# A change to a kernel

A Trainium2 kernel in raw Bass. Each change is traced through the code before it is run; then its result is given, and at the end why.

## The inputs

From the reference program:

~~~python
D_MODEL = 1024
BATCH = 1
SEQ = 256
DEPTH = 2
GRID_W = 64
CTX_LEN = 256
N_MIXERS = 4
DIFF_MIXER = 0
NA_MIXER = 1
GQA_MIXER = 2
CONV_MIXER = 3
HEAD_DIM = 64
ATTN_SCALE = HEAD_DIM ** -0.5
DIFF_HEADS = D_MODEL // (2 * HEAD_DIM)
NA_HEADS = D_MODEL // HEAD_DIM
NA_WR = 8
NA_WC = 16
NA_QC = 16
NA_KC = NA_QC + NA_WC
GQA_Q_HEADS = D_MODEL // HEAD_DIM
GQA_KV_HEADS = 4
GQA_GROUP = GQA_Q_HEADS // GQA_KV_HEADS
ROPE_THETA = 10000.0
Q_BLOCK = 128
CONV_WIDTH = 3
N_EXPERTS = 16
N_GROUPS = 4
GROUP_SIZE = N_EXPERTS // N_GROUPS
GROUP_SCORE_TOPK = 2
TOPK_GROUPS = 1
TOP_K = 2
EXPERT_FF = 512
NORM_EPS = 1e-6
NEG_INF = -1e30
kernel_name = 'hybrid_interleaved_diffusion_trunk_shared_router_moe'
_drawn_inputs = setup_inputs
def setup_inputs(seed: int = 0) -> dict:
    key = jax.random.key(seed)
    keys = iter(jax.random.split(key, 64))
    def nrm(shape, scale):
        return jax.random.normal(next(keys), shape, jnp.float32) * scale
    def gain(shape):
        return 1.0 + nrm(shape, 0.02)
    n_a, n_b, n_c, n_d = (len(range(m, DEPTH, N_MIXERS)) for m in range(N_MIXERS))
    d = D_MODEL
    fan = d ** -0.5
    return {
        'x': nrm((BATCH, SEQ, d), 1.0),
        'c': nrm((BATCH, d), 1.0),
        'ctx': nrm((BATCH, CTX_LEN, d), 1.0),
        'c_ctx': nrm((d,), 1.0),
        'ada_w': nrm((DEPTH, d, 6 * d), 0.5 * fan),
        'ada_b': nrm((DEPTH, 6 * d), 0.02),
        'norm1_g': gain((DEPTH, d)),
        'norm2_g': gain((DEPTH, d)),
        'final_norm_g': gain((d,)),
        'diff_w_qkv': nrm((n_a, d, 3 * d), fan),
        'diff_w_o': nrm((n_a, d, d), fan),
        'diff_lambda_q1': nrm((n_a, HEAD_DIM), 0.1),
        'diff_lambda_k1': nrm((n_a, HEAD_DIM), 0.1),
        'diff_lambda_q2': nrm((n_a, HEAD_DIM), 0.1),
        'diff_lambda_k2': nrm((n_a, HEAD_DIM), 0.1),
        'diff_subln_g': gain((n_a, 2 * HEAD_DIM)),
        'na_w_qkv': nrm((n_b, d, 3 * d), fan),
        'na_w_o': nrm((n_b, d, d), fan),
        'na_rpb': nrm((n_b, NA_HEADS, 2 * NA_WR - 1, 2 * NA_WC - 1), 0.1),
        'gqa_w_qkv': nrm((n_c, d, (GQA_Q_HEADS + 2 * GQA_KV_HEADS) * HEAD_DIM), fan),
        'gqa_w_o': nrm((n_c, GQA_Q_HEADS * HEAD_DIM, d), fan),
        'gqa_q_norm_g': gain((n_c, HEAD_DIM)),
        'gqa_k_norm_g': gain((n_c, HEAD_DIM)),
        'conv_w_in': nrm((n_d, d, 3 * d), fan),
        'conv_w': nrm((n_d, CONV_WIDTH, d), CONV_WIDTH ** -0.5),
        'conv_w_out': nrm((n_d, d, d), fan),
        'router_w': nrm((d, N_EXPERTS), fan),
        'router_bias': nrm((N_EXPERTS,), 0.01),
        'moe_w_gate': nrm((DEPTH, N_EXPERTS, d, EXPERT_FF), fan),
        'moe_w_up': nrm((DEPTH, N_EXPERTS, d, EXPERT_FF), fan),
        'moe_w_down': nrm((DEPTH, N_EXPERTS, EXPERT_FF, d), EXPERT_FF ** -0.5),
    }
def setup_inputs(seed=0):
    import zlib
    import numpy as np
    out = dict(_drawn_inputs(seed))
    spreads = {}
    factors = {'final_norm_g': 9.164, 'diff_subln_g': 3.757, 'na_rpb': 25.848}
    for name, (base, spread) in spreads.items():
        noise = np.random.default_rng([zlib.crc32(name.encode()), seed]).standard_normal(out[name].shape)
        drawn = base * np.exp(spread * noise) if base else spread * noise
        out[name] = jnp.asarray(drawn.astype(out[name].dtype))
    for name, factor in factors.items():
        out[name] = (out[name] * factor).astype(out[name].dtype)
    return out
~~~

## The kernel

This version passes the check below. Parts that the changes do not touch are left out, as marked.

~~~python
import math
from contextlib import ExitStack
import numpy as np
import concourse.bass as bass
from concourse import mybir
F32 = mybir.dt.float32
F32R = mybir.dt.float32r
I32 = mybir.dt.int32
ALU = mybir.AluOpType
ACT = mybir.ActivationFunctionType
X_AXIS = mybir.AxisListType.X
P = 128
D = 1024
KC = D // P
SEQ = 256
CTX = 256
LAYERS = 2
TILES = (SEQ + CTX) // P
CTX_TILES = CTX // P
GRID_W = 64
GRID_H = SEQ // GRID_W
HD = 64
SCALE = HD ** -0.5
EPS = 1e-6
DIFF_HEADS = D // (2 * HD)
NA_HEADS = D // HD
NA_WR, NA_WC = 8, 16
# ... lines 28 to 30 left out
N_EXP, N_GRP = 16, 4
# ... lines 32 to 36 left out
SLOTS = 32
GROUPS = P // SLOTS
MAX_BLOCKS = N_EXP + (2 * (SEQ + CTX) - N_EXP) // SLOTS
BLK_COLS = MAX_BLOCKS + 3
ROUND = 1.5 * 2.0 ** 23
SET_KB = (0, 48, 96)
H_KB, R_KB, ARENA_KB = 144, 160, 184
TILES_OF = [list(range(TILES)), list(range(CTX_TILES, TILES))]
# ... lines 45 to 54 left out
def constants():
# ... lines 56 to 73 left out
    row, col = (tok // GRID_W).astype(np.float32), (tok % GRID_W).astype(np.float32)
# ... lines 75 to 80 left out
    valid = (keys >= c0) & (keys < c0 + NA_WC)
# ... lines 82 to 84 left out
def build_trunk(nc, x, c, ctx, c_ctx, ada_w, ada_b, norm1_g, norm2_g, final_norm_g, diff_w_qkv, diff_w_o,
# ... lines 86 to 88 left out
    with ExitStack() as stack:
        def sb(name, shape, dt=F32):
            return stack.enter_context(nc.sbuf_tensor(name, shape, dt))
        def sem(name):
            return stack.enter_context(nc.semaphore(name))
# ... lines 94 to 111 left out
        ao = over("ao", SET_KB[2] + 32, [P, TILES, D])
# ... lines 113 to 117 left out
        bias = over("bias", R_KB, [P, NA_HEADS, 6, GRID_W])
# ... lines 119 to 121 left out
        resid = sb("resid", [P, TILES, D])
# ... lines 123 to 131 left out
        stat = sb("stat", [P, 4, 4 * DIFF_HEADS])
# ... lines 133 to 141 left out
        ps = stack.enter_context(nc.psum_tensor("ps", [P, 8, 512], F32))
# ... lines 143 to 145 left out
        lam_products = small_in[:, 4 * P:4 * P + 2 * HD].rearrange("p (a b) -> p a b", b=HD)
        def tm(l, t):
            if l == 0:
                return tm_all[:, t]
# ... lines 150 to 157 stand in the diff
        NORM_AT = {"1 of 0": 0, "sub": TILES, "2 of 0": TILES + 1, "1 of 1": 2 * TILES + 1, "2 of 1": 3 * TILES + 1}
        def norm_step(name):
            return NORM_AT[name] + 1
        def squares(name):
            return {"1 of 0": 1, "2 of 0": TILES + 1, "1 of 1": 3 * TILES + 1, "2 of 1": 4 * TILES + 1}[name]
        FG = FF // GROUPS
        DG = D // GROUPS
        def moe_part(at, n):
            return moe[:, at:at + n]
        rt = moe_part(0, 1024).rearrange("p (i w) -> p i w", w=TILES * N_EXP)
        oh_slot = moe_part(1024, 2 * TILES * SLOTS).rearrange("p (q s) -> p q s", s=SLOTS)
        oh_blk = moe_part(1280, 2 * TILES * BLK_COLS).rearrange("p (q s) -> p q s", s=BLK_COLS)
        ones = moe_part(2080, P)
        blk_none = moe_part(1024, DG)
        blk_in = [moe_part(2208 + b * DG, DG) for b in range(2)]
        blk_inT = moe_part(2720, DG).rearrange("p (k s) -> p k s", s=SLOTS)
        blk_silu, blk_act = moe_part(2976, FG), moe_part(3104, FG)
        blk_actT = moe_part(3232, FG).rearrange("p (k s) -> p k s", s=SLOTS)
        blk_out = [moe_part(3360 + b * DG, DG) for b in range(2)]
# ... lines 177 to 180 left out
        def const(name, n=None):
            lo, hi = CONST_AT[name]
            return cst[:, lo:hi]
        ident = const("ident")
# ... lines 185 to 191 left out
        s_bias_done = sem("bias_masked")
# ... lines 193 to 207 left out
        s_rows = sem("rows_loaded")
# ... lines 209 to 233 left out
        s_wm = [sem(f"wo_products_{l}") for l in range(LAYERS)]
        s_we = [sem(f"wo_added_{l}") for l in range(LAYERS)]
        s_h = [sem(f"h2_ready_{l}") for l in range(LAYERS)]
        s_hst = [sem(f"h2_stored_{l}") for l in range(LAYERS)]
# ... lines 238 to 245 stand in the diff
        s_rk = [sem(f"ranks_{l}") for l in range(LAYERS)]
        s_oh = [sem(f"slot_marks_{l}") for l in range(LAYERS)]
        s_tab = [sem(f"slot_table_{l}") for l in range(LAYERS)]
        s_idx = [sem(f"plan_ready_{l}") for l in range(LAYERS)]
# ... lines 250 to 257 left out
        m_ix = [sem(f"block_indices_{l}") for l in range(LAYERS)]
# ... lines 259 to 277 left out
        for l in range(LAYERS):
            groups = (range(6), (2, 3, 4, 5, 0, 1))[l]
            jobs = [(g, t) for g in groups for t in (TILES_OF[l] if g < 2 else range(TILES))]
# ... lines 281 to 288 left out
            def add_qkv(g, slot):
                last = max(n for n, (gg, _) in enumerate(jobs) if gg == g)
# ... lines 291 to 334 left out
        def split_weights(eng, l, p, half):
# ... lines 336 to 340 left out
            if eng is nc.scalar:
# ... lines 342 to 347 left out
                eng.copy(high, strip(l, st)[:, ks]).then_inc(s_whi, 1)
# ... lines 349 to 352 left out
        def split_inputs(eng, l, s, half):
            ks, cols = slice(half * KC // 2, (half + 1) * KC // 2), slice(s * CTX, s * CTX + (CTX, SEQ)[s])
            number = sum(HALF_INPUTS[:l]) + 2 * s + half
            if eng is nc.scalar:
                for copied in (s_heA, s_heD):
                    eng.wait_ge(copied[l], s * KC // 2 + (half + 1) * KC // 4)
                eng.copy(x_high[:, ks, cols], hT[:, ks, cols]).then_inc(s_xhi, 1)
# ... lines 360 to 364 left out
        def stream_in(eng, l, s):
            for half in range(2):
                j = 2 * half + (eng is nc.vector)
                eng.wait_ge(s_ht[l][s], j + 1)
                for c in range(2):
# ... lines 370 to 372 left out
                    shift, scale = mod[:, l, k, s:s + 1], mod[:, l, KC + k, s:s + 1]
                    if eng is nc.scalar:
                        eng.activation(dst, src, ACT.Identity, bias=shift, scale=scale).then_inc(s_heA[l], 1)
                    else:
                        eng.tensor_scalar(dst, src, scale, shift, ALU.mult, ALU.add).then_inc(s_heD[l], 1)
# ... lines 378 to 400 left out
        NT = [len(t) for t in TILES_OF]
        HALF = D // 2
        def scaled(l, m):
            return sum(NT[:l]) + m + 1
# ... lines 405 to 408 left out
        def _(sp):
# ... lines 410 to 428 left out
            sp.dma_start(resid[:, 0:CTX_TILES], ctx.rearrange("a (t p) d -> p (a t) d", p=P)).then_inc(s_x, 16)
            sp.dma_start(resid[:, CTX_TILES:TILES], x.rearrange("a (t p) d -> p (a t) d", p=P)).then_inc(s_x, 16)
            for j in range(2, ADA_QKV + 1):
                load_strip(0, j)
            for i, v in enumerate((diff_lambda_q1, diff_lambda_k1, diff_lambda_q2, diff_lambda_k2)):
# ... lines 434 to 436 left out
            def load_rows(l, targets):
                for i, piece, s in targets:
                    src = bass.AP(mod_dram[l], (piece * KC * 2 + s) * P, [[0, P], [2 * P, KC], [1, P]])
                    sp.dma_start(rows[:, i].rearrange("p (k n) -> p k n", n=P), src).then_inc(s_rows, 16)
# ... lines 441 to 458 left out
            def later_expert(l, e, which):
                blocks = sp.value_load(plan[0:1, bass.ds(e - 2, 1)], min_val=1, max_val=MAX_BLOCKS)
                for w, used in enumerate((m_gu, m_gu, m_dn)):
# ... lines 462 to 464 left out
            def load_experts(l):
# ... lines 466 to 468 left out
                for w, used, value in ((0, s_wm, 2 * NT[l] - 1), (1, s_wm, 2 * NT[l])):
                    sp.wait_ge(used[l], value)
                    expert_weights(l, w, 2, 2)
                if l == 0:
# ... lines 473 to 479 stand in the diff
                    for which in range(3):
                        later_expert(l, 3 * i + 3 + which, which)
                later_expert(l, N_EXP - 1, 0)
                return (sp.value_load(plan[0:1, N_EXP - 1:N_EXP], min_val=1, max_val=MAX_BLOCKS),
                        sp.value_load(plan[0:1, N_EXP + 1:], min_val=N_EXP // 2, max_val=(MAX_BLOCKS + 1) // 2))
            def load_expert_rows(l, pairs):
# ... lines 486 to 488 left out
                for m, t in enumerate(TILES_OF[l]):
# ... lines 490 to 500 left out
            for j, used in enumerate((m_gu, m_gu, m_dn)):
# ... lines 502 to 504 left out
            sp.wait_ge(s_cb[0], NT[0])
            for par in range(2):
                for h in range(NA_HEADS):
                    src = bass.AP(na_rpb.tensor, h * RPB_H * RPB_W + (NA_WR - 1 - 2 - par) * RPB_W + NA_WC - GRID_W,
                                  [[1, GRID_W], [RPB_W, 6], [1, GRID_W]])
                    sp.dma_start(bias[par * GRID_W:(par + 1) * GRID_W, h], src).then_inc(s_bias, 16)
# ... lines 511 to 519 left out
            load_rows(1, [(i, piece, 1) for i, piece in enumerate((2, 3, 4, 5))])
# ... lines 521 to 523 left out
            for m, t in enumerate(TILES_OF[1]):
                sp.wait_ge(s_fin, m + 1)
                sp.dma_start(out[0, m * P:(m + 1) * P, :], heads_out(1, t)).then_inc(s_out, 16)
            sp.wait_ge(s_out, 16 * NT[1])
        @block.gpsimd
        def _(pool):
            def in_turn():
                pool.sem_inc(s_turn, 1)
            fills = [0]
            def fill(dst, value):
                fills[0] += 1
                pool.memset(dst, value).then_inc(s_set, 1)
# ... lines 536 to 553 stand in the diff
                def gather(b, idx=None):
                    idx = gather_idx[:, b:b + 1] if idx is None else idx
                    pool.indirect_dma_start(blk_in[b], None, h_rows, bass.IndirectOffsetOnAxis(ap=idx, axis=0),
                                            bounds_check=last_row, oob_is_err=False).then_inc(m_ga[l][b], 16)
                def scatter(b, src):
# ... lines 559 to 561 left out
                pool.wait_ge(s_hst[l], 16 * NT[l])
                for b in range(2):
                    gather(b, slot_idx[:, b:b + 1])
                pool.memset(blk_none, 0.0).then_inc(m_ix[l], 1)
                pool.wait_ge(m_ix[l], 2)
                pool.tensor_copy(scatter_idx[:, 1:2], slot_idx[:, 2 * BLK_COLS - 1:2 * BLK_COLS]).then_inc(m_ix[l], 1)
                pool.tensor_copy(scatter_idx[:, 0:1], slot_idx[:, 2 * BLK_COLS - 1:2 * BLK_COLS]).then_inc(m_ix[l], 1)
                pool.wait_ge(m_ix[l], 4)
# ... lines 570 to 576 left out
                for b in range(2):
                    pool.wait_ge(m_xt[l], b + 1)
                    pool.tensor_copy(gather_idx[:, b:b + 1], slot_idx[:, b + 2:b + 3]).then_inc(m_ix[l], 1)
                    pool.wait_ge(m_ix[l], b + 5)
                    in_turn()
                    gather(b)
                with pool.Fori(1, pairs) as j:
                    for b in range(2):
                        pool.wait_ge(m_xt[l], 2 * j + b + 1)
                        in_turn()
                        pool.tensor_copy(gather_idx[:, b:b + 1], slot_idx[:, bass.ds(2 * j + b + 2, 1)]).then_inc(m_ix[l], 1)
                        pool.wait_ge(m_ix[l], 4 * j + 2 * b + 3)
# ... lines 589 to 592 left out
                        pool.tensor_copy(scatter_idx[:, b:b + 1], slot_idx[:, bass.ds(2 * j + b + BLK_COLS - 2, 1)]) \
                            .then_inc(m_ix[l], 1)
                        pool.wait_ge(m_ix[l], 4 * j + 2 * b + 4)
# ... lines 596 to 599 left out
                for b in range(2):
                    pool.wait_ge(m_sc[l][b], pairs * 16 + 16 * b)
                    in_turn()
                    pool.tensor_copy(scatter_idx[:, b:b + 1], slot_idx[:, bass.ds(2 * pairs + b + BLK_COLS - 2, 1)]) \
                        .then_inc(m_ix[l], 1)
                    pool.wait_ge(m_ix[l], 4 * pairs + b + 3)
                    in_turn()
                    pool.wait_ge(m_y[l], 2 * pairs + b)
                    in_turn()
                    scatter(b, blk_out[b])
# ... lines 610 to 621 stand in the diff
                act.activation(dst, src, ACT.Square, accum_out=stat[:, 0, t:t + 1]).then_inc(s_sq, 1)
            act.wait_ge(s_vec, 1)
            act.wait_ge(s_set, 1)
            for s in range(2):
                act.activation(cond[:, :, s], vec[:, 8 * s:8 * s + 8], ACT.Silu).then_inc(s_cond, 1)
            def copy_mod(a):
# ... lines 628 to 630 left out
                act.copy(mod_part[:], ps[:, mod_banks(a)[0]]).then_inc(s_adc, 1)
            def norm1(l, t):
                square_rows(t, resid[:, t], tm(l, t))
                act.wait_ge(s_ms, norm_step(f"1 of {l}") + t)
                act.activation(stat[:, 2, t:t + 1], stat[:, 1, t:t + 1], ACT.Sqrt).then_inc(s_rt, 1)
            def weigh_first(l, m):
                act.wait_ge(s_yl[l][m % 2], 32 * (m // 2 + 1))
                y1 = val[:, 2 * (m % 2)]
                act.activation(y1, y1, ACT.Copy, scale=wts[:, 0, m:m + 1]).then_inc(s_w1[l], 1)
# ... lines 640 to 646 left out
            for l in range(LAYERS):
# ... lines 648 to 662 left out
                def copy_turned(m, g, t):
# ... lines 664 to 666 left out
                    if g >= 2:
                        act.copy(kT[:, kk, t * P:(t + 1) * P], src).then_inc(s_qc[l], 1)
                        return
                    q_to, t0 = (qT, t) if l == 0 else (q_lat, t - CTX_TILES)
                    act.copy(q_to[:, kk, t0 * P:(t0 + 1) * P], src).then_inc(s_qc[l], 1)
                last = None
                for n, (g, t) in enumerate(qkv_jobs[l]):
# ... lines 674 to 680 left out
                    if qkv_copy[l][n][0] == "act":
# ... lines 682 to 689 left out
                        act.activation(dst, ps[:, n % 2], ACT.Copy,
                                       scale=SCALE if g < 2 else 1.0).then_inc(s_qeA[l], 1)
# ... lines 692 to 698 left out
                if l == 0:
                    def exps(u):
# ... lines 701 to 705 left out
                        for cc in range(2):
                            act.activation(hT[:, 2 * (u % 3) + cc, 0:nk], ps[:, 2 * (u % 2) + cc, 0:nk], ACT.Exp,
                                           bias=att[:, u % 3, cc:cc + 1],
                                           accum_out=att[:, u % 3, 4 + cc:5 + cc]).then_inc(s_ex[0], 1)
                    def copy_probs(u):
# ... lines 711 to 715 left out
                        act.copy(hT[:, 6 + u % 2, 0:nk], ps[:, (4, 7)[u % 2], 0:nk]).then_inc(s_pc[0], 1)
                    def copy_out(u):
                        t, h = units[0][u]
                        act.wait_ge(s_pv[0], u + 1)
                        act.activation(ps[:, 5, 2 * HD:4 * HD], ps[:, 5, 0:2 * HD], ACT.Square,
                                       accum_out=stat[:, 0, 8 * t + h:8 * t + h + 1]).then_inc(s_hs, 1)
                        act.copy(heads_out(0, t)[:, h * 2 * HD:(h + 1) * 2 * HD], ps[:, 5, 0:2 * HD]).then_inc(s_oe[0], 1)
# ... lines 723 to 733 left out
                    act.activation(stat[:, 2], stat[:, 1], ACT.Sqrt).then_inc(s_rt, 1)
                else:
                    def copy_probs1(u):
# ... lines 737 to 739 left out
                        act.copy(hT[:, 4 + u % 2], ps[:, (4, 7)[u % 2]]).then_inc(s_pc[1], 1)
                    U = len(units[1])
                    for u, (t, h) in enumerate(units[1]):
# ... lines 743 to 745 left out
                        act.activation(hT[:, u % 4], ps[:, u % 4], ACT.Exp, bias=att[:, u % 4, 0:1],
# ... lines 747 to 751 left out
                def turned_out(m):
                    t = TILES_OF[l][m]
                    if l == 0 and m == 0:
                        act.wait_ge(s_lam, 3)
                    for hf in range(2):
                        act.wait_ge(s_ot[l], 2 * m + hf + 1)
                        dst = hT[:, 4 * hf:4 * hf + 4, t * P:(t + 1) * P]
                        src = ps[:, 4 + hf].rearrange("p (k t) -> p k t", t=P)
                        if l == 0:
                            act.activation(dst, src, ACT.Copy, scale=subln[:, 0:1]).then_inc(s_oc[l], 1)
                        else:
                            act.copy(dst, src).then_inc(s_oc[l], 1)
                def square_half(m, hf):
                    t = TILES_OF[l][m]
                    act.wait_ge(s_we[l], 2 * m + hf + 1)
                    if hf == 1:
                        act.wait_ge(s_sq, squares(f"2 of {l}") + 2 * m)
                    act.activation(ps[:, 7], resid[:, t, hf * HALF:(hf + 1) * HALF], ACT.Square,
# ... lines 770 to 776 stand in the diff
                    square_half(m, 1)
# ... lines 778 to 787 stand in the diff
                turned_out(0)
                for m in range(NT[l]):
                    if m + 1 < NT[l]:
# ... lines 791 to 797 stand in the diff
                        store_h(m - 1)
# ... lines 799 to 805 stand in the diff
                def copy_block_out(b):
                    act.copy(blk_out[b], ps[:, 5, 0:DG]).then_inc(m_y[l], 1)
                gate = ps[:, 0, 0:FG]
                with act.Fori(0, pairs) as j:
                    act.activation(att[:, 0, 3:4], att[:, 0, 0:1], ACT.Silu)
# ... lines 811 to 829 left out
            for m, t in enumerate(TILES_OF[1]):
                act.wait_ge(s_cb[1], m + 1)
                act.activation(heads_out(1, t), resid[:, t], ACT.Square, accum_out=stat[:, 0, t:t + 1]).then_inc(s_sq, 1)
            act.wait_ge(s_fms, 1)
            act.activation(stat[:, 2, 0:TILES], stat[:, 1, 0:TILES], ACT.Sqrt).then_inc(s_frt, 1)
        @block.vector
        def _(dve):
            steps = [0]
            def step(ins):
                steps[0] += 1
                ins.then_inc(s_v, 1)
                dve.wait_ge(s_v, steps[0])
# ... lines 842 to 845 left out
            tt, ts, stt = dve.tensor_tensor, dve.tensor_scalar, dve.scalar_tensor_tensor
# ... lines 847 to 857 left out
            def modulation(l, first, last):
                cols = slice(first * KC, last * KC)
# ... lines 860 to 872 left out
            def norm1(l, t):
# ... lines 874 to 877 left out
                ts(tm(l, t), resid[:, t], stat[:, 3, t:t + 1], None, ALU.mult).then_inc(s_xn[l], 1)
            def add_experts(l, m):
                t = TILES_OF[l][m]
                if l == 0:
                    dve.wait_ge(s_rows, 16 * 8)
# ... lines 883 to 887 left out
            def router_weights(l):
                dve.wait_ge(s_ada, 2 * ADA)
                for s in range(l, 2):
                    shift, scale = (mod[:, l, piece * KC:(piece + 1) * KC, s].unsqueeze(2).to_broadcast([P, KC, N_EXP]) for piece in (3, 4))
# ... lines 892 to 895 left out
            for l in range(LAYERS):
# ... lines 897 to 921 left out
                for n, (g, t) in enumerate(qkv_jobs[l]):
# ... lines 923 to 946 left out
                    scale = SCALE if g < 2 else 1.0
# ... lines 948 to 952 left out
                    step(tt(dst[:, 0::2], by_cos[:, 0::2], by_sin[:, 1::2], ALU.subtract))
                    sync(tt(dst[:, 1::2], by_cos[:, 1::2], by_sin[:, 0::2], ALU.add), s_qeD[l])
                if l == 0:
# ... lines 956 to 964 left out
                    def probs(u):
# ... lines 966 to 971 left out
                        step(ts(p1, p1, a[:, 7:8], lam[:, 5:6], ALU.mult, ALU.mult))
                        stt(p0, p0, a[:, 6:7], p1, ALU.mult, ALU.add).then_inc(s_pr, 1)
# ... lines 974 to 989 left out
                    sync(mean_square(stat[:, 1], stat[:, 0], 2 * HD), s_ms)
                    dve.wait_ge(s_rt, norm_step("sub"))
                    step(dve.reciprocal(stat[:, 3], stat[:, 2]))
                    def normalise_heads(m):
                        o = heads_out(0, m).rearrange("p (h d) -> p h d", d=2 * HD)
                        r = stat[:, 3, 8 * m:8 * m + 8].unsqueeze(2).to_broadcast([P, DIFF_HEADS, 2 * HD])
# ... lines 996 to 1002 stand in the diff
                        step(dve.reciprocal(att[:, u % 4, 3:4], att[:, u % 4, 2:3]))
                        dve.wait_ge(s_pv[1], u + 1)
                        ts(heads_out(1, t)[:, h * HD:(h + 1) * HD], ps[:, 5 + u % 2, 0:HD], att[:, u % 4, 3:4], None,
                           ALU.mult).then_inc(s_oe[1], 1)
                    for u, (t, h) in enumerate(units[1]):
# ... lines 1008 to 1011 left out
                        step(tt(loc, loc, bias[:, h, lo:lo + GRID_H].rearrange("p r c -> p (r c)"), ALU.add))
# ... lines 1013 to 1022 left out
                if l == 0:
                    dve.wait_ge(s_rows, 16 * 6)
                else:
                    dve.wait_ge(s_rows, 16 * (8 + 4))
                def add_out(m, hf):
                    t = TILES_OF[l][m]
                    j = 2 * m + hf
                    cols = slice(hf * HALF, (hf + 1) * HALF)
# ... lines 1031 to 1036 stand in the diff
                    step(mean_square(stat[:, 1, t:t + 1], stat[:, 0, t:t + 1], D))
                    dve.wait_ge(s_sq, squares(f"2 of {l}") + 2 * m + 1)
# ... lines 1039 to 1044 stand in the diff
                        ALU.mult, ALU.add).then_inc(s_lgs, 1)
                dve.wait_ge(s_lg[l], 1)
                step(dve.tensor_copy(logit_shift[:, l:2], ps[:, 6, (TILES + l) * N_EXP:(TILES + 2) * N_EXP]
                                     .rearrange("p (s e) -> p s e", e=N_EXP)))
                for m in range(NT[l]):
# ... lines 1050 to 1053 left out
                finish_row(NT[l] - 1)
                nt = NT[l]
# ... lines 1056 to 1058 left out
                dve.wait_ge(s_lg[l], nt + 1)
# ... lines 1060 to 1063 left out
                rb = rbias[:].unsqueeze(1).to_broadcast([P, nt, N_EXP])
                step(tt(r3(2), r3(1), rb, ALU.add))
                sel = r3(2, nt * N_GRP, GRP)
                sums = rt[:, 3:5, :].rearrange("p i w -> p (i w)")[:, 0:nt * N_GRP * 6].rearrange("p (a b) -> p a b", b=6)
                step(tt(sums[:, :, 0:2], sel[:, :, 0:2], sel[:, :, 2:4], ALU.add))
                step(tt(sums[:, :, 2:4], sel[:, :, 0:4:2], sel[:, :, 1:4:2], ALU.add))
                step(tt(sums[:, :, 4:5], sel[:, :, 0:1], sel[:, :, 3:4], ALU.add))
                step(tt(sums[:, :, 5:6], sel[:, :, 1:2], sel[:, :, 2:3], ALU.add))
                g5, g6, g7 = rt[:, 5, 0:nt * N_GRP], rt[:, 6, 0:nt * N_GRP], rt[:, 7, 0:nt * N_GRP]
                step(dve.tensor_reduce(g5, sums, X_AXIS, ALU.max))
                def first_best(dst, src, rev, a, b, tmp):
                    mx = rt[:, 15, 0:a]
                    step(dve.tensor_reduce(mx, src, X_AXIS, ALU.max))
                    step(tt(tmp, src, mx.unsqueeze(2).to_broadcast([P, a, b]), ALU.is_equal))
                    step(tt(tmp, tmp, rev.unsqueeze(1).to_broadcast([P, a, b]), ALU.mult))
                    step(dve.tensor_reduce(mx, tmp, X_AXIS, ALU.max))
                    step(tt(dst, tmp, mx.unsqueeze(2).to_broadcast([P, a, b]), ALU.is_equal))
                first_best(r3(6, nt, N_GRP), r3(5, nt, N_GRP), const("rev_group"), nt, N_GRP, r3(7, nt, N_GRP))
                step(ts(g7, g6, NEG, -NEG, ALU.mult, ALU.add))
                s4 = r3(3, nt * N_GRP, GRP)
                step(tt(s4, sel, g7.unsqueeze(2).to_broadcast([P, nt * N_GRP, GRP]), ALU.add))
                first_best(r3(8), r3(3), const("rev_expert"), nt, N_EXP, r3(4))
                step(stt(rt[:, 3, 0:w], rt[:, 8, 0:w], -3.0 * NEG, rt[:, 3, 0:w], ALU.mult, ALU.add))
                first_best(r3(9), r3(3), const("rev_expert"), nt, N_EXP, r3(4))
                sync(tt(rt[:, 10, 0:w], rt[:, 8, 0:w], rt[:, 9, 0:w], ALU.add), s_ch[l])
# ... lines 1089 to 1117 left out
                tt(oh_slot[:, 0:Q], slot, rt[:, 13, 0:Q].unsqueeze(2).to_broadcast([P, Q, SLOTS]), ALU.is_equal).then_inc(s_oh[l], 1)
# ... lines 1119 to 1122 left out
                tt(here, here, dest.unsqueeze(3).to_broadcast([P, 2, nt, BLK_COLS]), ALU.mult).then_inc(s_oh[l], 1)
# ... lines 1124 to 1146 left out
                with dve.Fori(0, pairs) as j:
                    for b in range(2):
# ... lines 1149 to 1153 left out
                        tt(blk_act, up, blk_silu, ALU.mult).then_inc(m_ac[l], 1)
# ... lines 1155 to 1165 left out
            dve.wait_ge(s_sq, squares("2 of 1") + 3 * NT[1] - 1)
# ... lines 1167 to 1170 left out
            for m, t in enumerate(TILES_OF[1]):
                stt(heads_out(1, t), resid[:, t], stat[:, 3, t:t + 1], rows[:, 4], ALU.mult, ALU.mult).then_inc(s_fin, 1)
        @block.tensor
        def _(pe):
# ... lines 1175 to 1184 left out
            def mod_products(a):
# ... lines 1186 to 1191 left out
                for k in range(KC):
                    q = 32 * (k % 4)
                    mm = pe.matmul(ps[q:q + 32, mod_banks(a)[0], :], cond[:, k, :], strip(0, at[0]["ada", a])[:, k, :],
                                   start=(k < 4), stop=(k >= 4), skip_group_check=True)
                mm.then_inc(s_ada, 1)
            def mod_turn(a):
                pe.wait_ge(s_adc, a + 1)
                for k in range(4):
                    mm = turn(ps[:, mod_banks(a)[1], k * P:(k + 1) * P], mod_part[:, k * P:(k + 1) * P])
                mm.then_inc(s_adt, 1)
# ... lines 1202 to 1207 left out
            for l in range(LAYERS):
                def turn_stream(s):
# ... lines 1210 to 1215 left out
                    for j, bank in enumerate(STREAM_BANKS[s]):
                        for c in range(2):
                            for t in range(2):
                                mm = turn(ps[:, bank, (2 * c + t) * P:(2 * c + t + 1) * P],
                                          tm(l, 2 * s + t)[:, (2 * j + c) * P:(2 * j + c + 1) * P])
                        mm.then_inc(s_ht[l][s], 1)
                def turn_qk(n):
# ... lines 1223 to 1228 left out
                    for k in range(4):
                        mm = (turn_mirrored if mirrored else turn)(ps[:, 4 + m % 2, k * P:(k + 1) * P],
                                  tm(l, 0)[:, (m % 2) * STRIP + k * P:(m % 2) * STRIP + (k + 1) * P])
                    mm.then_inc(s_qt[l], 1)
                for n, (g, t) in enumerate(qkv_jobs[l]):
# ... lines 1234 to 1246 left out
                    for k in range(KC):
# ... lines 1248 to 1256 left out
                        for i, (x_part, w_part) in enumerate(((x_high, high), (x_high, low), (x_low, high))):
                            mm = pe.matmul(ps[:, n % 2], x_part[:, k, tok], w_part, start=(k == 0 and i == 0),
                                           stop=(k == KC - 1 and i == 2))
                        if k == KC // 2 - 1 and is_last:
                            mm.then_inc(s_half, 1)
                    mm.then_inc(s_qm[l], 1)
# ... lines 1263 to 1280 left out
                if l == 0:
                    def scores(u):
# ... lines 1283 to 1286 left out
                        for cc in range(2):
                            dims = slice(cc * HD, (cc + 1) * HD)
                            mm = pe.matmul(ps[:, 2 * (u % 2) + cc, 0:nk], qT[dims, h, t * P:(t + 1) * P],
                                           kT[dims, h, 0:nk], start=True, stop=True)
                        mm.then_inc(s_sc[0], 1)
                    def turn_probs(u):
# ... lines 1293 to 1296 left out
                        for k in range(key_tiles(t)):
                            mm = turn(ps[:, (4, 7)[u % 2], k * P:(k + 1) * P], hT[:, 2 * (u % 3), k * P:(k + 1) * P])
                        mm.then_inc(s_pt[0], 1)
                    def attend(u):
# ... lines 1301 to 1305 left out
                        for k in range(nk):
                            mm = pe.matmul(ps[:, 5, 0:2 * HD], hT[:, 6 + u % 2, k * P:(k + 1) * P],
                                           val[:, k, h * 2 * HD:(h + 1) * 2 * HD], start=(k == 0), stop=(k == nk - 1))
                        mm.then_inc(s_pv[0], 1)
# ... lines 1310 to 1324 left out
                else:
# ... lines 1326 to 1333 left out
                    def turn_probs1(u):
# ... lines 1335 to 1337 left out
                        for k in range(TILES):
                            mm = turn(ps[:, (4, 7)[u % 2], k * P:(k + 1) * P], hT[:, u % 4, k * P:(k + 1) * P])
                        mm.then_inc(s_pt[1], 1)
                    def attend1(u):
# ... lines 1342 to 1345 left out
                        for k in range(TILES):
                            mm = pe.matmul(ps[:, 5 + u % 2, 0:HD], hT[:, 4 + u % 2, k * P:(k + 1) * P],
                                           val[:, k, h * HD:(h + 1) * HD], start=(k == 0), stop=(k == TILES - 1))
                        mm.then_inc(s_pv[1], 1)
# ... lines 1350 to 1357 left out
                def turn_out(m):
                    t = TILES_OF[l][m]
# ... lines 1360 to 1363 left out
                    for hf in range(2):
                        if m >= 1:
                            pe.wait_ge(s_oc[l], 2 * (m - 1) + hf + 1)
                        for k in range(4):
                            mm = (turn_mirrored if l == 1 else turn)(
                                ps[:, 4 + hf, k * P:(k + 1) * P], heads_out(l, t)[:, (4 * hf + k) * P:(4 * hf + k + 1) * P])
                        mm.then_inc(s_ot[l], 1)
                def project_out(m):
                    t = TILES_OF[l][m]
                    for hf in range(2):
                        j = 2 * m + hf
                        if j >= 2:
                            pe.wait_ge(s_we[l], j - 1)
                        if m == 0:
                            wait_strip(pe, l, at[l]["wo", hf])
                        for k in range(KC):
                            if hf == 0 and k % (KC // 2) == 0:
                                pe.wait_ge(s_oc[l], 2 * m + k // (KC // 2) + 1)
                            mm = pe.matmul(ps[:, j % 2], hT[:, k, t * P:(t + 1) * P], strip(l, at[l]["wo", hf])[:, k, :],
                                           start=(k == 0), stop=(k == KC - 1))
                            if k == KC - 1:
                                mm.then_inc(s_wm[l], 1)
                            if hf == 0 and m >= 1 and k == 1:
                                turn_row(m - 1, 1)
                            if hf == 0 and m >= 1 and k == KC - 2:
                                logits(m - 1, 1)
                            if hf == 1 and k == KC // 2:
                                turn_row(m, 0)
                def turn_row(m, hf):
                    t = TILES_OF[l][m]
                    pe.wait_ge(s_we[l], 2 * m + hf + 1)
                    if m >= 1:
                        pe.wait_ge(s_h2A[l], 2 * (m - 1) + hf + 1)
                    for k in range(4):
                        mm = turn(ps[:, 2 + hf, k * P:(k + 1) * P], resid[:, t, (4 * hf + k) * P:(4 * hf + k + 1) * P])
                    mm.then_inc(s_h2t[l], 1)
                def logits(m, hf):
# ... lines 1401 to 1407 stand in the diff
                turn_out(0)
                if l == 0:
                    pe.wait_ge(s_late, 16 * LATE_LOADS)
                    pe.wait_ge(s_modR, 2)
                pe.wait_ge(s_mod, 4 + l)
                one = const("block")[:, 1:2].to_broadcast([P, P])
                for s in range(l, 2):
                    mm = pe.matmul(ps[:, 6, (TILES + s) * N_EXP:(TILES + s + 1) * N_EXP], one, logit_shift[:, s], start=True, stop=True)
                mm.then_inc(s_lg[l], 1)
                for m in range(NT[l]):
                    if m + 1 < NT[l]:
# ... lines 1419 to 1421 left out
                turn_row(NT[l] - 1, 1)
                logits(NT[l] - 1, 1)
                pe.wait_ge(s_set, l + 2)
                pe.wait_ge(s_oc[l], 2 * NT[l])
                pe.wait_ge(s_ch[l], 1)
                nt = NT[l]
                w = nt * N_EXP
                both = rt[:, 10:12, :].rearrange("p i w -> p (i w)")
                pe.matmul(ps[:, 4, 0:w + N_EXP], const("before"), both[:, 0:w + N_EXP], start=True, stop=False)
                for j in range(nt):
                    later = both[:, j * N_EXP:(j + 1) * N_EXP].unsqueeze(1).to_broadcast([P, nt - j, N_EXP])
                    mm = pe.matmul(ps[:, 4, (j + 1) * N_EXP:w + N_EXP].rearrange("p (a b) -> p a b", b=N_EXP), ones, later,
                                   start=False, stop=(j == nt - 1))
                mm.then_inc(s_rk[l], 1)
                pe.wait_ge(s_oh[l], 2)
                for q in range(2 * nt):
                    for g in range(GROUPS):
                        mm = pe.matmul(ps[g * SLOTS:(g + 1) * SLOTS, 4, P:P + BLK_COLS], oh_slot[:, q], oh_blk[:, q],
                                       start=(q == 0), stop=(q == 2 * nt - 1), skip_group_check=True)
                mm.then_inc(s_tab[l], 1)
                def block_products(bank, n_out, lhs_T, n_chunks, weights):
                    for k in range(n_chunks):
                        for g in range(GROUPS):
                            mm = pe.matmul(ps[g * SLOTS:(g + 1) * SLOTS, bank, 0:n_out], lhs_T[:, k, :], weights(k, g),
                                           start=(k == 0), stop=(k == n_chunks - 1), skip_group_check=True)
                    return mm
# ... lines 1448 to 1451 left out
                def downs(i, which):
# ... lines 1453 to 1455 left out
                    block_products(5, DG, blk_actT, FF // P, lambda k, g: down[:, k, g * DG:(g + 1) * DG]).then_inc(m_dn[l], 1)
# ... lines 1457 to 1511 left out
~~~

## The check

Each version is built for the chip and then run in the instruction-level simulator with its race detector on. The run must end, and the outputs must be finite and agree with the reference within bounds. A version can fail by a data race, a semaphore race, a deadlock, NaN or inf, wrong values, a read of memory that it has not written, or a refusal by the build. The simulator fills memory that was never written with NaN and refuses most reads of bytes that still belong to an earlier tile.

## Change 1, to the kernel above

~~~diff
--- before.py
+++ after.py
@@ -150,8 +150,8 @@
             return tm_ctx[:, t] if t < CTX_TILES else tm_lat[:, t - CTX_TILES]
         def heads_out(l, t):
             return ao[:, t - TILES_OF[l][0]]
-        def turned_rows(l, t):
-            return heads_out(l, t).rearrange("p (k t) -> p k t", t=P)
+        def turned_row(l, m):
+            return ao[:, (m + 1) % TILES if l == 0 else 2 + m].rearrange("p (k t) -> p k t", t=P)
         def row(l, piece, t):
             s = int(t >= CTX_TILES)
             return rows[:, 2 * (piece % 3) + s if l == 0 else piece]
@@ -238,8 +238,6 @@
         s_h2t = [sem(f"h2_turned_{l}") for l in range(LAYERS)]
         s_h2A = [sem(f"h2_turned_copied_act_{l}") for l in range(LAYERS)]
         s_lg = [sem(f"logits_{l}") for l in range(LAYERS)]
-        s_xs = sem("h2_scaled")
-        s_pl = sem("pool_steps")
         s_lgs = sem("logits_scaled")
         s_le = [sem(f"logit_exps_{l}") for l in range(LAYERS)]
         s_ch = [sem(f"choices_{l}") for l in range(LAYERS)]
@@ -473,7 +471,7 @@
                     sp.wait_ge(s_we[0], 2 * NT[0])
                     load_rows(0, [(s, 5, s) for s in range(2)])
                 sp.wait_ge(s_hst[l], 16 * NT[l])
-                sp.wait_ge(s_h2t[l], 2 * NT[l])
+                sp.wait_ge(s_lg[l], NT[l] + 1)
                 expert_weights(l, 2, 2, 2)
                 sp.wait_ge(s_idx[l], 2)
                 with sp.Fori(0, (N_EXP - 4) // 3) as i:
@@ -536,18 +534,10 @@
                 pool.wait_ge(s_set, fills[0])
             fill(cond[:], 0.0)
             for l in range(LAYERS):
-                pool.wait_ge(s_rows, 16 * (6, 12)[l])
-                for m, t in enumerate(TILES_OF[l]):
-                    h2 = heads_out(l, t)
-                    pool.wait_ge(s_xs, scaled(l, m))
-                    pool.tensor_tensor(h2, h2, row(l, 2, t), ALU.mult).then_inc(s_pl, 1)
-                    pool.wait_ge(s_pl, scaled(l, m))
-                    pool.tensor_tensor(h2, h2, row(l, 1, t), ALU.add).then_inc(s_h[l], 1)
-                    if m == NT[l] - 2:
-                        pool.wait_ge(s_lg[l], NT[l] + 1)
-                        fill(ones, 1.0)
-                        pool.memset(moe_part(2208, 2 * DG), 0.0).then_inc(m_ix[l], 1)
-                        pool.wait_ge(m_ix[l], 1)
+                pool.wait_ge(s_lg[l], NT[l] + 1)
+                fill(ones, 1.0)
+                pool.memset(moe_part(2208, 2 * DG), 0.0).then_inc(m_ix[l], 1)
+                pool.wait_ge(m_ix[l], 1)
                 h_rows = h_dram[l][0:NT[l] * P].rearrange("n (g f) -> (n g) f", g=GROUPS)
                 made = y_dram[l].rearrange("n (g f) -> (n g) f", g=GROUPS)
                 last_row, last_made = pool.to_reg(GROUPS * NT[l] * P - 1), pool.to_reg(GROUPS * 2 * TILES * P - 1)
@@ -610,12 +600,13 @@
                 if l == 0:
                     pool.wait_ge(s_small, 16 * VECTOR_LOADS)
                     pool.wait_ge(s_bias, 16 * 2 * NA_HEADS)
-                    table = bias[:].rearrange("p h r c -> p (h r) c")
-                    valid = const("valid").unsqueeze(1).to_broadcast([P, NA_HEADS * 6, GRID_W])
-                    invalid = const("invalid").unsqueeze(1).to_broadcast([P, NA_HEADS * 6, GRID_W])
-                    pool.tensor_tensor(table, table, valid, ALU.mult).then_inc(s_bias_done, 1)
-                    pool.wait_ge(s_bias_done, 1)
-                    pool.tensor_tensor(table, table, invalid, ALU.add).then_inc(s_bias_done, 1)
+                    valid = const("valid").unsqueeze(1).to_broadcast([P, 6, GRID_W])
+                    invalid = const("invalid").unsqueeze(1).to_broadcast([P, 6, GRID_W])
+                    for h in range(NA_HEADS):
+                        pool.tensor_tensor(bias[:, h], bias[:, h], valid, ALU.mult).then_inc(s_bias_done, 1)
+                    for h in range(NA_HEADS):
+                        pool.wait_ge(s_bias_done, NA_HEADS)
+                        pool.tensor_tensor(bias[:, h], bias[:, h], invalid, ALU.add).then_inc(s_bias_done, 1)
         @block.scalar
         def _(act):
             def square_rows(t, src, dst):
@@ -770,7 +761,9 @@
                                    accum_out=stat[:, 0, 8 * hf + t:8 * hf + t + 1]).then_inc(s_sq, 1)
                 def copy_turned_row(m, hf):
                     act.wait_ge(s_h2t[l], 2 * m + hf + 1)
-                    act.copy(turned_rows(l, TILES_OF[l][m])[:, 4 * hf:4 * hf + 4],
+                    if l == 0 and m == NT[0] - 1 and hf == 0:
+                        act.wait_ge(s_hst[0], 16)
+                    act.copy(turned_row(l, m)[:, 4 * hf:4 * hf + 4],
                              ps[:, 2 + hf].rearrange("p (k t) -> p k t", t=P)).then_inc(s_h2A[l], 1)
                 def finish_row(m):
                     t = TILES_OF[l][m]
@@ -778,10 +771,6 @@
                     copy_turned_row(m, 1)
                     act.wait_ge(s_ms, norm_step(f"2 of {l}") + m)
                     act.activation(stat[:, 2, t:t + 1], stat[:, 1, t:t + 1], ACT.Sqrt).then_inc(s_rt, 1)
-                def scale_row(m):
-                    t = TILES_OF[l][m]
-                    act.wait_ge(s_lgs, scaled(l, m))
-                    act.activation(heads_out(l, t), resid[:, t], ACT.Copy, scale=stat[:, 3, t:t + 1]).then_inc(s_xs, 1)
                 def store_h(m):
                     act.wait_ge(s_h[l], m + 1)
                     act.dma_start(h_dram[l][m * P:(m + 1) * P, :], heads_out(l, TILES_OF[l][m])).then_inc(s_hst[l], 16)
@@ -791,7 +780,6 @@
                         turned_out(m + 1)
                     if m >= 1:
                         finish_row(m - 1)
-                        scale_row(m - 1)
                     square_half(m, 0)
                     copy_turned_row(m, 0)
                     if m >= 1:
@@ -799,7 +787,6 @@
                 finish_row(NT[l] - 1)
                 act.wait_ge(s_lgs, scaled(l, NT[l] - 1))
                 act.activation(rt[:, 0, 0:NT[l] * N_EXP], logit_rows[:, 0:NT[l] * N_EXP], ACT.Exp, scale=-1.0).then_inc(s_le[l], 1)
-                scale_row(NT[l] - 1)
                 store_h(NT[l] - 1)
                 act.wait_ge(s_idx[l], 2)
                 pairs = act.value_load(plan[0:1, N_EXP + 1:], min_val=N_EXP // 2, max_val=(MAX_BLOCKS + 1) // 2)
@@ -996,7 +983,7 @@
                         tt(o, o, r, ALU.mult).then_inc(s_on, 1)
                     normalise_heads(0)
                 else:
-                    dve.wait_ge(s_bias_done, 2)
+                    dve.wait_ge(s_bias_done, 2 * NA_HEADS)
                     def scale_out(u):
                         t, h = units[1][u]
                         dve.wait_ge(s_ex[1], u + 1)
@@ -1031,6 +1018,7 @@
                     dve.wait_ge(s_wm[l], j + 1)
                     step(tt(ps[:, j % 2], ps[:, j % 2], row(l, 0, t)[:, cols], ALU.mult))
                     sync(tt(resid[:, t, cols], resid[:, t, cols], ps[:, j % 2], ALU.add), s_we[l])
+                    step(tt(heads_out(l, t)[:, cols], resid[:, t, cols], row(l, 2, t)[:, cols], ALU.mult))
                 def finish_row(m):
                     t = TILES_OF[l][m]
                     dve.wait_ge(s_sq, squares(f"2 of {l}") + 2 * m)
@@ -1039,6 +1027,7 @@
                     sync(stt(stat[:, 1, t:t + 1], stat[:, 0, 8 + t:9 + t], 1.0 / D, stat[:, 1, t:t + 1], ALU.mult, ALU.add), s_ms)
                     dve.wait_ge(s_rt, norm_step(f"2 of {l}") + m)
                     step(dve.reciprocal(stat[:, 3, t:t + 1], stat[:, 2, t:t + 1]))
+                    stt(heads_out(l, t), heads_out(l, t), stat[:, 3, t:t + 1], row(l, 1, t), ALU.mult, ALU.add).then_inc(s_h[l], 1)
                     dve.wait_ge(s_lg[l], m + 2)
                     cols = slice(m * N_EXP, (m + 1) * N_EXP)
                     stt(logit_rows[:, cols], ps[:, 6, cols], stat[:, 3, t:t + 1], logit_shift[:, int(t >= CTX_TILES)],
@@ -1401,7 +1390,7 @@
                     t = TILES_OF[l][m]
                     pe.wait_ge(s_h2A[l], 2 * m + hf + 1)
                     for k in range(4 * hf, 4 * hf + 4):
-                        mm = pe.matmul(ps[:, 6, m * N_EXP:(m + 1) * N_EXP], turned_rows(l, t)[:, k, :],
+                        mm = pe.matmul(ps[:, 6, m * N_EXP:(m + 1) * N_EXP], turned_row(l, m)[:, k, :],
                                        router_w2[:, int(t >= CTX_TILES), k, :], start=(k == 0), stop=(k == KC - 1))
                     if hf == 1:
                         mm.then_inc(s_lg[l], 1)
~~~

### Trace

1. The hunks in order.
- `turned_rows` becomes `turned_row(l, m)`: layer 0 uses `ao[:, (m + 1) % TILES]`, layer 1 uses `ao[:, 2 + m]`.
- Semaphores `s_xs` and `s_pl` go.
- The SP load of expert set 2, third matrix, waits `s_lg[l] >= NT+1` instead of `s_h2t`.
- GpSimd loses the h2 multiply and add. It fills `ones` and clears `moe_part(2208, ...)` after `s_lg >= NT+1`.
- The bias mask becomes 16 multiplies and 16 adds, one of each per head, on `s_bias_done`. DVE waits for 32.
- ACT's copy goes to the new `turned_row`, with `wait_ge(s_hst[0], 16)` at l=0, m=3, hf=0. `scale_row` goes.
- DVE `add_out` writes `resid * row 2` into `heads_out`. `finish_row` does one `stt` into `heads_out` and increments `s_h`.
- PE `logits` reads `turned_row`.

2. Removed semaphores. `s_xs` was incremented only by ACT's `scale_row` and awaited by GpSimd. `s_pl` was used only by GpSimd. Both sides are removed together in the printed lines. `s_h` now has one increment per `finish_row(m)`, and `store_h(m)` waits `m + 1`, so the count matches.

3. Bias mask. Are the adds ordered after the multiplies across Q7 cores? The first add waits `s_bias_done >= 16`. Only 16 multiplies are issued by then, so all must be complete. Later adds find the value already at 16 or above, and each touches its own `bias[:, h]`. DVE waits `2 * NA_HEADS` = 32, the full total. Broadcasting [P, 64] to [P, 6, 64] matches `bias[:, h]`. Sound.

4. Layer 0 slots by hand. Turned rows m=0,1,2,3 go to ao slots 1,2,3,0. Head outputs and h2 of tile m use slot m. For m=0, ACT writes slot 1 while head outputs of tile 1 live there. ACT runs `turned_out(1)` earlier, which waits `s_ot >= 3` and `4`, so PE has finished reading slot 1 through `turn_out(1)`. The same holds for m=1 (slot 2) and m=2 (slot 3).

5. Does DVE overwrite slot m+1 in `add_out(m+1, 0)` before PE has read turned row m? DVE waits `s_wm >= 2(m+1)+1`. That increment is on the k=7 matmul of `project_out(m+1)`, hf=0. `logits(m, 1)` is issued at `k == KC - 2`, so before it. The Trainium skill, in the TensorE page, states that matmuls start and complete in program order. So the reads are done, and `logits` waited `s_h2A`, so ACT's writes are done too. The call `logits(m, 0)` is among omitted lines and is not judged.

6. DVE's new writes. `add_out(m, hf)` writes slot m after `project_out(m)`, itself after `turn_out(m)`, so the old head outputs are consumed. The multiply reads `resid` after `sync(..., s_we[l])` and is itself a `step`. The `stt` in `finish_row` reads `stat[:, 3]` after a step and `heads_out` after stepped multiplies. All inputs are SBUF, with one [P,1] scalar and shapes [P, 1024]. Legal.

7. Are rows loaded? DVE waits `s_rows` 96 at layer 0 and 192 at layer 1 before `add_out`, the same totals GpSimd had used. Row 2 at layer 0 sits in rows 4 and 5. The piece-5 reload targets rows 0 and 1 only, after `s_we[0] >= 8`. `row(0, 1)` sits in rows 2 and 3, which the layer-1 load replaces later. SP waits `s_cb[0] >= 4` before its bias loads, which precede that load.

8. Layer 1: turned rows m=0,1 take slots 2 and 3, and h2 takes slots 0 and 1, so they are disjoint. What else aliases slots 2 and 3 then is in omitted lines. The third matrix of set 2 lands in the ao area. SP waits `s_hst >= 16*NT` and `s_lg >= NT+1`. The latter covers the last logits matmul, hence all turned reads.

9. GpSimd fill: `ones` is read by PE after `s_set >= l + 2`, and the fill follows `s_lg >= NT+1`. That is the same gate as before, without the h2 work. No cycle: `s_lg` needs PE and ACT copies, not GpSimd. DVE raises `s_h` before its `s_lg` wait, so ACT's `store_h` does not hang on it.

10. The wrap slot. At m=3, ACT writes turned row 3 over slot 0, the source of `store_h(0)`. What has ACT issued by then? By its loop:
- m=0: no store.
- m=1: `copy_turned_row(1, 0)`, then `store_h(0)`.
- m=2: `finish_row(1)`, `copy_turned_row(2, 0)`, `store_h(1)`.
- m=3: `finish_row(2)`, `square_half(3, 0)`, `copy_turned_row(3, 0)` with the wait for 16.

So two DMAs, each `.then_inc(s_hst[l], 16)` on one semaphore, have been issued. The possible total is 32.

11. Is store 0 forced complete before store 1 is issued? `store_h(1)` waits only `s_h[0] >= 2`, which DVE raises. Neither DVE nor ACT waits on `s_hst[0]` anywhere in between. SP's only wait on it is for 64, after all stores. So both stores can be in flight.

12. Does same-queue issue save it? The Trainium skill, in the DMA page, says completion is not FIFO per issuing engine. Each of up to 16 engines posts its own +1, and two DMAs sharing a semaphore can meet a wait with mixed increments. For example, 12 from store 0 and 4 from store 1 give 16 while four engines are still reading slot 0. Then the ACT copy overwrites source bytes of `h_dram` rows 0 to 127. The value 16 does not identify store 0, so the wait can be met by different increments.

13. Other waits on DMA semaphores in printed code: `s_hst` at `16 * NT`, `s_bias` at its total, `s_out` at its total, `s_rows` at 96 before any seventh load can issue (that needs `s_we[0] >= 8`), and `s_yl` and `m_ga` split by parity. These are totals or separated slots, unlike the new 16 of an outstanding 32. In time store 0 is probably long finished, so values would likely come out right. The fault is one of missing order.

14. Weighing. Steps 2 to 9 show no certain fault in values, shapes or progress. The remaining fault is the wait in step 10. It is a semaphore race at its root, with a data race on ao slot 0 as the consequence. The wait is met before the overwriting copy, so the forecast is that the detector reports the semaphore race first. A pass would need the checker to treat same-queue stores as finishing in order.

Verdict before the run: it fails with a semaphore race (chance of passing: 22 in 100).

### Result

The version failed with a semaphore race.

~~~text
SemaphoreRace: Activation (I-1537) waits for semaphore $178 h2_stored_0 >= 16, which can be met by Activation (I-1508) (incremented it to 16) and also by Activation (I-1525) (incremented it to 32): on hardware the wait may pass after either.
~~~

## Trying a fix

Steps 10 to 12 found it: I-1537 is the copy's wait for `s_hst[0]` at 16, and I-1508 and I-1525 are stores 0 and 1. The wait must precede the issue of store 1, so it belongs in `store_h(1)`, which runs before turned row 3.

~~~diff
--- before.py
+++ after.py
@@ -762,6 +762,4 @@
                 def copy_turned_row(m, hf):
                     act.wait_ge(s_h2t[l], 2 * m + hf + 1)
-                    if l == 0 and m == NT[0] - 1 and hf == 0:
-                        act.wait_ge(s_hst[0], 16)
                     act.copy(turned_row(l, m)[:, 4 * hf:4 * hf + 4],
                              ps[:, 2 + hf].rearrange("p (k t) -> p k t", t=P)).then_inc(s_h2A[l], 1)
@@ -774,4 +772,6 @@
                 def store_h(m):
                     act.wait_ge(s_h[l], m + 1)
+                    if l == 0 and m == 1:
+                        act.wait_ge(s_hst[0], 16)
                     act.dma_start(h_dram[l][m * P:(m + 1) * P, :], heads_out(l, TILES_OF[l][m])).then_inc(s_hst[l], 16)
                 turned_out(0)
~~~

Only store 0 can supply the 16 now, because store 1 is issued after the wait. ACT's order then puts the copy into slot 0 after store 0 has finished. Store 0 is already issued, so no cycle arises, and the totals of 64 and 32 stay. The remaining risk is a fault that the first one hid, such as an unseen use of slots 2 and 3 in layer 1. That weighs little. Chance of passing: 87 in 100.

The patched version passed the check.

The run passes, so it confirms the forecast in the simulator; the patched version was not run on a chip. The patch cures the fault and gives up the overlap of stores 0 and 1 in layer 0: ACT issues store 1 only after store 0 has landed. "The wait must precede the issue of store 1" is too strong, since a separate semaphore for store 0 would also identify it, and a wait for 32 at the copy would cover both stores. The check names no other wait.

## Why change 1 failed

The deciding rule is in the DMA page of the Trainium skill: completion is not FIFO per issuing engine, and two DMAs in flight on one semaphore can fill a count together. Before the change each turned row sat in its own tile's slot, so no copy reused a store's source, and the printed waits on `s_hst[0]` were for its full 64. A chip is exposed too: the copy could overwrite slot 0 while some DMA engines still read it, spoiling rows of `h_dram`. How often that would happen was not tested.

The trace in hindsight. The verdict before the run was right, and steps 10 to 12 decided it. The patched version's pass also settles for the simulator the bias mask's 32 increments, the slot reuse of steps 4 and 5, the new DVE writes of step 6 and the absence of a deadlock. Steps 5 and 8 left omitted lines open: the place of `logits(m, 0)` and what else aliases slots 2 and 3. The check names no fault there. Step 13 slips in its list: the printed code only increments `m_ga` and shows no wait on it, while printed waits such as those on `m_sc` are missing from the list. The verdict does not rest on that.

To carry over. When a wait on a semaphore shared by several DMAs guards a buffer, count every increment that may have been issued, by any engine, when the wait passes. An increment that the wait does not count is safe if it is ordered after the wait or after the increments that the wait counts. Otherwise the wait can count it too, or the DMA that matters can get its own semaphore.
